# A change to a kernel

A Trainium2 kernel in raw Bass. Each change is traced through the code before it is run; then its result is given, and at the end why.

## The inputs

From the reference program:

~~~python
D_MODEL = 1024
BATCH = 1
SEQ = 512
DEPTH = 1
HEAD_DIM = 64
DSA_HEADS = 8
DIFF_HEADS = 4
DIFF_DIM = 64
IDX_HEADS = 8
IDX_DIM = 64
TOPK_MAX = 256
D_FF = 4 * D_MODEL
ROPE_THETA = 10000.0
EPS = 1e-6
Q_BLOCK = 128
NEG = -1e30
DSA_W = DSA_HEADS * HEAD_DIM
DIFF_W = DIFF_HEADS * 2 * DIFF_DIM
MIX_W = DSA_W + DIFF_W
IN_SIZES = (DSA_W, DSA_W, DSA_W,
            IDX_HEADS * IDX_DIM, IDX_DIM, IDX_HEADS,
            DIFF_W, DIFF_W, DIFF_W)
IN_COLS = int(sum(IN_SIZES))
SPLIT_POINTS = tuple(int(v) for v in np.cumsum(IN_SIZES)[:-1])
f32 = jnp.float32
N_HEADS_ATTN = 8
N_KV_HEADS = 2
HEAD_DIM_ATTN = 64
ATTN_GROUP = N_HEADS_ATTN // N_KV_HEADS
WINDOW = 128
ATTN_BLOCK = WINDOW
N_REL_BUCKETS = 32
REL_MAX_DISTANCE = 128
N_HEADS_MLSTM = 4
HEAD_DIM_MLSTM = 128
MLSTM_CHUNK = 64
CONV_WIDTH = 5
ATTN_Q_W = N_HEADS_ATTN * HEAD_DIM_ATTN
ATTN_KV_W = N_KV_HEADS * HEAD_DIM_ATTN
MLSTM_W = N_HEADS_MLSTM * HEAD_DIM_MLSTM
MLSTM_GATE_W = 2 * 2 * N_HEADS_MLSTM
def setup_inputs(seed=0):
    out = dict(first_inputs(seed))
    for name, value in second_inputs(seed + 1).items():
        if name != "x":
            out[name + "_2"] = value
    return out
def setup_inputs(seed=0):
    import zlib
    import numpy as np
    out = dict(_drawn_inputs(seed))
    spreads = {}
    factors = {'g_post_mix': 2.721,
     'g_pre_mlp': 2.857,
     'g_post_mlp': 2.903,
     'lambda_q1': 8.0,
     'norm1_g_2': 8.0,
     'attn_q_gain_2': 8.0,
     'attn_k_gain_2': 8.0,
     'attn_sink_2': 8.0,
     'rel_bias_table_2': 2.926,
     'mlstm_conv_b_2': 64.0,
     'mlstm_out_gain_2': 8.0,
     'merge_b_2': 8.0,
     'norm2_g_2': 4.714,
     'b_router_group_2': 5.27,
     'b_router_expert_2': 7.163}
    for name, (base, spread) in spreads.items():
        noise = np.random.default_rng([zlib.crc32(name.encode()), seed]).standard_normal(out[name].shape)
        drawn = base * np.exp(spread * noise) if base else spread * noise
        out[name] = __import__('jax').numpy.asarray(drawn.astype(out[name].dtype))
    for name, factor in factors.items():
        out[name] = (out[name] * factor).astype(out[name].dtype)
    return out
~~~

## The kernel

This version passes the check below. Parts that the changes do not touch are left out, as marked.

~~~python
import math
from contextlib import ExitStack
import numpy as np
import concourse.bass as bass
from concourse import mybir
F32 = mybir.dt.float32
I32 = mybir.dt.int32
ALU = mybir.AluOpType
ACT = mybir.ActivationFunctionType
AX = mybir.AxisListType
P = 128
D = 1024
SEQ = 512
NT = SEQ // P
KT = D // P
HD = 64
D_FF = 4 * D
FT = D_FF // P
EPS = 1e-6
NEG = -1e30
LOWEST = -3.0e38
TAKEN = -3.4e38
TOPK = 128
IDX_SCALE = (8 ** -0.5) * (64 ** -0.5)
LAM_INIT = 0.8 - 0.6 * math.exp(-0.3 * 0)
CONV = 5
DM = 128
MROWS = 36
NE, NG, EPG = 32, 4, 8
BLK = 64
NBLK = -(-SEQ // BLK)
N_SMALL = 15
MAXJOBS = 2 * SEQ // BLK
TURN = 5
ROUND = 1.5 * 2.0 ** 23
FIXED = 4
DOUBLE_AT = (6, 12, 18, 24)
DOUBLES = len(DOUBLE_AT)
STATIC = NE + DOUBLES
BLOCKS = STATIC + MAXJOBS + 2
def block_order():
    plain = iter(range(FIXED + DOUBLES, NE))
    order = []
    for q in range(NE):
        if q in DOUBLE_AT:
            t = DOUBLE_AT.index(q)
            order += [(q, FIXED + t), (q, NE + t)]
        else:
# ... lines 49 to 55 stand in the diff
    ctx = ExitStack()
    with ctx:
        def sb(name, shape, dt=F32):
            return ctx.enter_context(nc.sbuf_tensor(name, shape, dt))
        def sem(name):
            return ctx.enter_context(nc.semaphore(name))
        ps = ctx.enter_context(nc.psum_tensor("ps", [P, 8, 512], F32))
        W = sb("W", [P, 8 * 4096 + 8 * 516])
        ring = [W[:, s * 4096:(s + 1) * 4096] for s in range(2)]
        R = W[:, 2 * 4096:6 * 4096]
        x = W[:, 6 * 4096:7 * 4096].rearrange("p (i d) -> p i d", i=NT)
        hT = W[:, 7 * 4096:8 * 4096].rearrange("p (k t) -> p k t", k=KT)
        mix = sb("mix", [P, NT, D])
        yT = sb("yT", [P, KT, SEQ])
        cbuf = W[:, 8 * 4096:]
        def in_w(n):
            return W[:, n * 4096:(n + 1) * 4096]
        PIECES = [in_w(3), in_w(4), in_w(5), in_w(0), in_w(1), in_w(2),
                  yT[:, :, :].rearrange("p a b -> p (a b)"), in_w(8), mix[:, :, :].rearrange("p a b -> p (a b)"),
                  in_w(7), in_w(6)]
        N_PIECES = len(PIECES)
        def weights(m):
            return PIECES[m % N_PIECES].rearrange("p (k n) -> p k n", k=4 if m % 3 == 2 else 8)
        stage = sb("stage", [P, 2, D])
        smb = sb("smb", [P, 4, 512])
        ptb = sb("ptb", [P, 2, 512])
        gb = sb("gb", [P, D])
        ident = sb("ident", [P, P])
        cmask = sb("cmask", [P, 512])
        fmask = sb("fmask", [P, P])
        rope = yT[:, 0:2, :]
        ones = sb("ones", [P, P])
        gcol = sb("gcol", [P, 7, 8])
        small = sb("small", [P, 640])
        cur = [0]
        def col(n):
            a = cur[0]
            cur[0] += n
            assert cur[0] <= 640
            return small[:, a:a + n]
        ss, std, rstd = col(16), col(16), col(16)
        ssy, stdy, rsty = col(8), col(8), col(8)
        mx, nm, den, es = col(96), col(96), col(96), col(32)
        hss, hstd, hrs = col(32), col(32), col(32)
        lamv = col(8)
        epsc = col(1)
        first_scale = col(2)
        row_gain = col(KT)
        m8 = col(8)
        wi = sb("wi", [P, NT, 8])
        wi_rows = smb[64:72, 0, :]
        lam_in = cbuf[:, 0:4 * HD].rearrange("p (n d) -> p n d", n=4)
# ... lines 108 to 219 left out
        def work(*shape):
            n = int(np.prod(shape))
# ... lines 222 to 225 left out
            names = "abc"[:len(shape)]
            if len(shape) == 1:
                return v
            return v.rearrange(f"p ({' '.join(names)}) -> p {' '.join(names)}", **dict(zip(names, shape)))
        r_place = work(8)
        r_gm, r_low, r_v1, r_v2, r_dv, r_x2 = (work(NT) for _ in range(6))
        r_gd, r_ge, r_eq4, r_hg = (work(NT, NG) for _ in range(4))
        r_e, r_e2, r_eq8, r_h1, r_h2 = (work(NT, EPG) for _ in range(5))
# ... lines 234 to 236 left out
        r_two, r_jobs, r_near, r_far = (work(NE) for _ in range(4))
        r_one, r_ord, r_neg, r_move = (work(NE - FIXED) for _ in range(4))
# ... lines 239 to 281 left out
        x_load = [sem(f"x_load{i}") for i in range(NT)]
        small_load = sem("small_load")
        gb_load = sem("gb_load")
        gain_load, vecs_done, vecs_taken, first_taken = sem("gain_load"), sem("vecs_done"), sem("vecs_taken"), sem("first_taken")
        ring_load = [sem(f"ring_load{s}") for s in range(2)]
        branch_load, aside_load = sem("branch_load"), sem("aside_load")
        up_prod, up_kept, up_read, u_out = sem("up_prod"), sem("up_kept"), sem("up_read"), sem("u_out")
        w_sums, t_sums = sem("w_sums"), sem("t_sums")
        down_prod, down_kept, down_read = sem("down_prod"), sem("down_kept"), sem("down_read")
        dv = sem("dv")
        ac = sem("ac")
        sumsq_done, std_done = sem("sumsq_done"), sem("std_done")
        turn_src, turn_done, turn_evac = sem("turn_src"), sem("turn_done"), sem("turn_evac")
        proj_done = sem("proj_done")
        swap_done, rope_done = sem("swap_done"), sem("rope_done")
        val_done, wi_done, ki_dup = sem("val_done"), sem("wi_done"), sem("ki_dup")
        idx_done, relu_done, comb_done = sem("idx_done"), sem("relu_done"), sem("comb_done")
        lam_dot, lam_exp = sem("lam_dot"), sem("lam_exp")
        score_done, masked, negmax = sem("score_done"), sem("masked"), sem("negmax")
        exp_done, prob_ready = sem("exp_done"), sem("prob_ready")
        probT_done, pt_ready, pv_done = sem("probT_done"), sem("pt_ready"), sem("pv_done")
        o_sq, o_ss, o_std, o_evac = sem("o_sq"), sem("o_ss"), sem("o_std"), sem("o_evac")
        y_done, x_ready = sem("y_done"), sem("x_ready")
        ysumsq, ystd = sem("ysumsq"), sem("ystd")
        gates_raw, gate_abs, gate_rows = sem("gates_raw"), sem("gate_abs"), sem("gate_rows")
        conv_in, conv_done, qk_ready = sem("conv_in"), sem("conv_done"), sem("qk_ready")
        vone_done = sem("vone_done")
        vext_done, va2_done, sig_done = sem("vext_done"), sem("va2_done"), sem("sig_done")
        sq_done, ssb_done, hstd_done, qkn_done, kdup_done = (
            sem("sq_done"), sem("ssb_done"), sem("hstd_done"), sem("qkn_done"), sem("kdup_done"))
        btab_done, bline_ready, bline_store, bias_load = (
            sem("btab_done"), sem("bline_ready"), sem("bline_store"), sem("bias_load"))
        onehot_load = sem("onehot_load")
        grow_done, grow_evac, scan_done, gcol_done, acol_ready, em_ready = (
            sem("grow_done"), sem("grow_evac"), sem("scan_done"), sem("gcol_done"), sem("acol_ready"),
            sem("em_ready"))
        mb_done, nmd_done, wexp_done, qk_done, sw_done, num_done, hsum_done = (
            sem("mb_done"), sem("nmd_done"), sem("wexp_done"), sem("qk_done"), sem("sw_done"),
            sem("num_done"), sem("hsum_done"))
        mnorm_done = sem("mnorm_done")
        gate_sig, u_done = sem("gate_sig"), sem("u_done")
        gate_prod, gate_kept, gate_read = sem("gate_prod"), sem("gate_kept"), sem("gate_read")
        logits_done, r_exp, route_act = sem("logits_done"), sem("r_exp"), sem("route_act")
        h_store = [sem(f"h_store{s}") for s in range(2)]
        sel_ready, rank_done, slots_ready = sem("sel_ready"), sem("rank_done"), sem("slots_ready")
        wr_load, wr_scaled, masks_ready = sem("wr_load"), sem("wr_scaled"), sem("masks_ready")
        last_taken, first_ready, first_cols, first_copy = sem("last_taken"), sem("first_ready"), sem("first_cols"), sem("first_copy")
        root_ready, row_scaled = sem("root_ready"), sem("row_scaled")
        table_cols, table_rows = sem("table_cols"), sem("table_rows")
        fetches = sem("fetches")
        idT_done, ids_ready, job_ready = sem("idT_done"), sem("ids_ready"), sem("job_ready")
        piece_load = [sem(f"piece_load{p}") for p in range(N_PIECES)]
# ... lines 334 to 340 stand in the diff
        ov = {n: sem(f"over_{n}") for n in ("wa", "wb", "wd", "half_free")}
        out_store = sem("out_store")
        ASIDE = -1
        G1 = [("rope", 0, c, qiT[:, c, :]) for c in range(4)]
        G1 += [("ki", 1, 0, kiT), ("rope", ASIDE, 0, qdT[:, 0, :])]
        G1 += [("wi", ASIDE, 0, None)]
        N_IDX_FROM = len(G1)
        G1 += [("rope", ASIDE, c, qdT[:, c, :]) for c in range(1, 4)]
        G1 += [("rope", 2, c, kdT[:, c, :]) for c in range(4)]
        G1 += [("val", 3, i, vd[:, i, :]) for i in range(NT)]
        BESIDE1 = len(G1)
        for chunk, dst in ((4, qaT), (5, kaT)):
            G1 += [("rope", chunk, c, dst[:, c, :]) for c in range(4)]
        G1 += [("val", 6, i, va[:, i, :]) for i in range(NT)]
        def bank1(g):
            return 4 + g % 4 if g < BESIDE1 else 4 + g % 2
        def count1(g, kinds):
            return sum(G1[n][0] in kinds for n in range(g + 1))
        def piece(a):
            return (BESIDE1 + a // 2, a % 2) if a < 24 else None
        def group_over(a):
            return piece(a)[0] if a >= 0 and piece(a) and piece(a)[1] else None
        b = C_P2
        G2 = [("vm", b, i) for i in range(NT)]
        C_GATES = b + 1
        G2 += [("knorm", b + 1, 0), ("va2", b + 1, 0), ("va2", b + 1, 1)]
        G2 += [("qnorm", b + 2, c) for c in range(4)]
        BESIDE = len(G2)
        G2 += [("conv", b + 3, c) for c in range(4)] + [("conv", b + 4, c) for c in range(4)]
        G2 += [("om", b + 5, c) for c in range(4)]
        def bank2(g):
            n = g - len(G1)
            return 4 + n % 4 if n < BESIDE else 4 + (n + 1) % 2
        IDX = [(i, h) for i in range(1, NT) for h in range(8)]
        def idx_part(g):
            n = 4 * (g - N_IDX_FROM)
            return list(enumerate(IDX))[n:n + 4] if n >= 0 else []
        diffs, topks = [], []
        for i in range(NT):
            w = (i + 1) * P
            cm = cmask[:, 512 - w:512]
            for h in range(4):
                maps = [(qdT[64 * c:64 * c + 64, h, i * P:(i + 1) * P], kdT[64 * c:64 * c + 64, h, 0:w], cm)
                        for c in range(2)]
                diffs.append(dict(maps=maps, w=w, k0=0, v=vd, vc=(h * P, (h + 1) * P), oc=(h * P, (h + 1) * P),
                                  kind="diff", tile=i, h=h, g=i, dc=16 * i + 2 * h, last=h == 3, scale=HD ** -0.5))
            for h in range(8):
                r = 64 * (h % 2)
                m = cm if i == 0 else dmask[:, i - 1, 0:w]
                topks.append(dict(maps=[(qaT[r:r + 64, h // 2, i * P:(i + 1) * P], kaT[r:r + 64, h // 2, 0:w], m)],
                                  w=w, g=NT + i, kind="topk", tile=i, h=h, dc=16 * i + 8 + h, last=h == 7, scale=HD ** -0.5))
# ... lines 392 to 416 left out
        def whole(a):
            return [n for n, part in beside(a) if part == 1]
# ... lines 419 to 423 left out
        for half in range(2):
# ... lines 425 to 431 left out
        UP_ORDER += [(c, name) for c in range(2, 8) for name in PRODUCTS]
        DOWN_ORDER = [(n, name) for n in range(6) for name in PRODUCTS]
        DOWN_ORDER += [(n, name) for n in (6, 7) for name in PRODUCTS[:5]]
        DOWN_ORDER += [(n, name) for name in PRODUCTS[5:] for n in (6, 7)]
        def up_count(c, name):
            return UP_ORDER.index((c, name)) + 1
        def down_count(n, name):
            return DOWN_ORDER.index((n, name)) + 1
        def up_view(c):
            if c < 2:
                return R[:, 4096 * (3 - c):4096 * (4 - c)].rearrange("p (k n) -> p k n", k=KT)
            return ring_view(C_UP + c, KT, 512)
        for q in range(8):
            chunk_done[C_UP + q] = (up_prod, up_count(q, "P4"))
            chunk_done[C_DOWN + q] = (down_prod, down_count(q, "P4" if q != 6 else "P3"))
        READ_BY = dict(P2=1, P6=2, P3=4, P7=5, P5=6, P4=7)
        def up_bank(c, name):
            return (7 * c + PRODUCTS.index(name)) % 8
        def up_bank_free(c, name):
            p = PRODUCTS.index(name)
            if p == 0:
                return up_read, 7 * (c - 1)
            if p == 1:
                return up_kept, c + 2
            return up_read, 7 * (c - 1) + READ_BY[PRODUCTS[p - 1]]
        GATE_READ = dict(P2=1, P6=2, P3=4, P7=5, P4=7)
        def gate_bank(n):
            return 5 if n < 14 else 4 + (n - 14) % 4
        DOWN_BANK = dict(P1=0, P2=1, P5=2, P6=3, P3=4, P7=5, P4=6)
        T_PRE, T_MIX, T_MLP, T_N1, T_BR, T_N2 = range(6)
        NORM = {T_PRE: 0, T_MLP: 1, T_N1: 2, T_N2: 3}
        def turn_bank(n, i, half):
            if n in (T_MIX, T_MLP):
                return 2 + half
            if n == T_PRE:
                return (2 * i + half) % 7
            if n == T_BR:
                return i
            return (2 * i + half) % 4
        TURNS1 = [(T_MIX, 0), (T_MIX, 1), (T_MIX, 2), (T_MLP, 0), (T_MIX, 3), (T_MLP, 1), (T_MLP, 2), (T_MLP, 3)]
        def turned_by(n, i):
            if n in (T_MIX, T_MLP):
                return 8 + sum(len(turned_halves(a)) for a, _ in TURNS1[:TURNS1.index((n, i)) + 1])
            return {T_PRE: 0, T_N1: 20, T_BR: 28, T_N2: 32}[n] + len(turned_halves(n)) * (i + 1)
        def turned_halves(n):
            return (1,) if n in (T_MIX, T_BR) else (0, 1)
        def out_bank(i):
            return 0 if i == 2 else 4
        def last_of(q):
            return max(n for n, (r, _) in enumerate(ORDER) if r == q)
        REUSED = NE - 2
# ... lines 483 to 489 stand in the diff
        assert STATIC % 2 == 0
        block = ctx.enter_context(nc.Block())
        @block.sync
        def _(sp):
            for i in range(NT):
                sp.dma_start(x[:, i, :], io["x"][0, i * P:(i + 1) * P, :]).then_inc(x_load[i], 16)
            def load(c, src):
                if c >= 2:
                    sp.wait_ge(*chunk_done[c - 2])
                k, n = src.shape[1], src.shape[2]
                dst = kv_view(c) if c == C_GATES else ring_view(c, k, n)
                sp.dma_start(dst, src).then_inc(ring_load[c % 2], 16)
            def up_cols(at):
                return io["w_up"][0][:, at].rearrange("(k p) c -> p k c", p=P)
            for c in range(2):
                load(c, chunks[c])
            def bcast(src):
                return src.partition_broadcast(P)
            smalls = []
            def small_in(dst, src):
                smalls.append(dst)
                sp.dma_start(dst, src, allow_slow_non_contiguous=True).then_inc(small_load, 16)
            for n, name in enumerate(("lambda_q1", "lambda_k1", "lambda_q2", "lambda_k2")):
                small_in(lam_in[:, n, :], bcast(io[name][0]))
            small_in(rope[:, 0, :], io["rope_cos"])
            small_in(rope[:, 1, :], io["rope_sin"])
            small_in(gateb[:, :], bcast(io["mlstm_gate_b_2"][0].rearrange("a b c -> (a b c)")))
            small_in(sink[:, :], bcast(io["attn_sink_2"][0]))
            for h in range(2):
                small_in(gqk[64 * h:64 * h + 64, 0:1], io["attn_q_gain_2"][0].rearrange("(p o) -> p o", o=1))
                small_in(gqk[64 * h:64 * h + 64, 1:2], io["attn_k_gain_2"][0].rearrange("(p o) -> p o", o=1))
            small_in(btab[:, :], io["rel_bias_table_2"])
            small_in(br[:, 0:NG], bcast(io["b_router_group_2"][0]))
            small_in(br[:, NG:NG + NE], bcast(io["b_router_expert_2"][0]))
            assert len(smalls) == N_SMALL, len(smalls)
            sp.dma_start(onehot, io["bucket_onehot"]).then_inc(onehot_load, 16)
            sp.dma_start(wmask, io["window_mask"]).then_inc(onehot_load, 16)
            sp.dma_start(qd_w, cols_of(w1, QD, 512)).then_inc(aside_load, 16)
            for c in range(2, C_UP):
                load(c, chunks[c])
            for n in range(2):
                sp.wait_ge(ring_load[(C_UP + n) % 2], 16 * ((C_UP + n) // 2))
                sp.wait_ge(y_done, n + 1)
                sp.dma_start(up_view(n), up_cols(slice(n * 512, (n + 1) * 512))).then_inc(ring_load[(C_UP + n) % 2], 16)
            for n in range(2, 8):
                if n < 4:
                    sp.wait_ge(ring_load[(C_UP + n) % 2], 16 * ((C_UP + n) // 2))
                sp.wait_ge(*chunk_done[C_WO + n - 2 if n < 4 else C_UP + n - 2])
                sp.dma_start(up_view(n), up_cols(slice(n * 512, (n + 1) * 512))).then_inc(ring_load[(C_UP + n) % 2], 16)
            for n in range(8):
                half, q = n // 4, n % 4
# ... lines 541 to 548 left out
                for br_ in range(2):
                    load(C_MERGE + 2 * half + br_, cols_of(w2, MG + D * br_ + 512 * half, 512))
            names = ("w_expert_gate_2", "w_expert_up_2", "w_expert_down_2")
            source = [io[nm_].rearrange("l e (p k) n -> (l e) p k n", p=P) for nm_ in names]
            by_place = [io[nm_].rearrange("l e (k p) n -> (l e) p k n", p=P) for nm_ in names]
            def fixed(m):
                src = by_place if m // 3 < 2 and m % 3 < 2 else source
                sp.dma_start(weights(m), src[m % 3][m // 3]).then_inc(piece_load[m], 16)
            for half in range(2):
                c = C_MERGE + 4 + half
                sp.wait_ge(*chunk_done[c - 2])
                if half:
                    sp.wait_ge(y_done, 9)
                cols = slice(half * 512, (half + 1) * 512)
                wa = ring[c % 2][:, 0:2048].rearrange("p (k n) -> p k n", k=4)
                wm = ring[c % 2][:, 2048:4096].rearrange("p (k n) -> p k n", k=4)
                for kv, sm in enumerate((ring_load[c % 2], branch_load)):
                    sp.dma_start(wa[64 * kv:64 * kv + 64], io["w_branch_attn_2"][0][256 * kv:256 * kv + 256, cols]
                                 .rearrange("(g d) c -> d g c", d=HD)).then_inc(sm, 16)
                sp.dma_start(wm, io["w_branch_mlstm_2"][0][:, cols].rearrange("(k p) c -> p k c", p=P)
                             ).then_inc(branch_load, 16)
                if half == 0:
                    sp.wait_ge(turn_evac, turned_by(T_BR, NT - 1))
                    fixed(0)
                    sp.wait_ge(gate_read, 28)
                    fixed(1)
                    fixed(2)
            for half in range(2):
                load(C_WO2 + half, cols_of(io["w_out_2"][0], 512 * half, 512))
            sp.wait_ge(y_done, 18 + 2 * WO.index("M4"))
            fixed(6)
            sp.wait_ge(w_sums, 85)
            sp.wait_ge(y_done, 18 + 2 * WO.index("M5"))
            fixed(3)
            fixed(4)
            sp.wait_ge(t_sums, 45)
            sp.wait_ge(y_done, 18 + 2 * WO.index("M3"))
            fixed(7)
            sp.wait_ge(y_done, 18 + 2 * WO.index("M7"))
            fixed(5)
            for i in range(NT):
                sp.wait_ge(x_ready, WO_FINAL[i])
                sp.dma_start(out[0, i * P:(i + 1) * P, :], x[:, i, :]).then_inc(out_store, 16)
            sp.wait_ge(y_done, 18 + 2 * WO.index("M6"))
            fixed(8)
            sp.wait_ge(logits_done, 5)
            fixed(9)
            sp.wait_ge(row_scaled, NT)
            sp.wait_ge(out_store, 16 * NT)
            sp.wait_ge(first_cols, 2)
            fixed(10)
# ... lines 600 to 607 stand in the diff
            half_of(SPLIT[0], SPLIT[0] // 3, 0).then_inc(piece_load[SPLIT[0] % N_PIECES], 16)
            sp.wait_ge(job_ready, 1)
            which = expert_at(FIXED)
            half_of(SPLIT[1], which, 0).then_inc(piece_load[SPLIT[1] % N_PIECES], 16)
# ... lines 612 to 629 stand in the diff
                    which = sp.value_load(jobs[0:1, bass.ds(j, 1)], min_val=0, max_val=NE - 1)
                    sp.wait_ge(ov["half_free"], j + 1)
                    for half, nm_ in enumerate(("wa", "wb")):
                        if half:
                            sp.wait_ge(ex["gu"], j + STATIC)
                        ks = slice(4 * half, 4 * half + 4)
                        for q in range(2):
                            sp.dma_start(again[q][:, ks, :], source[q][which][:, ks, :]).then_inc(ov[nm_], 16)
                    sp.wait_ge(ex["down"], j + STATIC)
                    sp.dma_start(again[2], source[2][which]).then_inc(ov["wd"], 16)
                sp.wait_ge(rows_out, n * 16 + 16 * STATIC)
                sp.sem_inc(fetches, 1)
            sp.wait_ge(rows_out, 16 * STATIC)
            sp.wait_ge(out_store, 16 * NT)
        @block.gpsimd
        def _(pool):
            step = [0]
            def then(ins):
                step[0] += 1
                ins.then_inc(zero_ready, 1)
                pool.wait_ge(zero_ready, step[0])
            pool.memset(epsc[:, :], EPS).then_inc(const_ready, 1)
            for t, v in ((ident, 0.0), (cmask, 0.0), (fmask, 0.0), (ones, 0.0)):
                then(pool.memset(t[:, :], v))
            then(pool.affine_select(out=ident[:, :], in_=ident[:, :], compare_op=ALU.not_equal, fill=1.0,
                                    base=0, pattern=[[-1, P]], channel_multiplier=1))
            then(pool.affine_select(out=cmask[:, 384:512], in_=cmask[:, 384:512], compare_op=ALU.is_ge, fill=NEG,
                                    base=0, pattern=[[-1, P]], channel_multiplier=1))
            then(pool.affine_select(out=fmask[:, :], in_=fmask[:, :], compare_op=ALU.is_ge, fill=NEG,
                                    base=0, pattern=[[1, P]], channel_multiplier=-1))
            for r in range(2):
                then(pool.memset(ones[64 * r:64 * r + 64, 64 * r:64 * r + 64], 1.0))
            then(pool.iota(iti[:, :], pattern=[[1, P]], base=0, channel_multiplier=0))
            then(pool.tensor_copy(iot[:, 0:BLK + 1], iti[:, 0:BLK + 1]))
            pool.tensor_copy(iot[:, BLK + 1 + TURN:], iti[:, 1:BLK + 1 - TURN])
            then(pool.tensor_copy(iot[:, BLK + 1:BLK + 1 + TURN], iti[:, BLK + 1 - TURN:BLK + 1]))
            then(pool.iota(iti[:, 0:2 * NT], pattern=[[P, 2 * NT]], base=-2 * SEQ, channel_multiplier=1))
            then(pool.tensor_copy(tokid[:, :, :].rearrange("p c i -> p (c i)"), iti[:, 0:2 * NT]))
            pool.memset(gcol[:, 1, 0:4], 1.0).then_inc(const_ready, 1)
            pool.wait_ge(turn_evac, 8)
            pool.dma_start(gb[:, :], io["g_post_mix"].partition_broadcast(P).rearrange("p o d -> p (o d)")).then_inc(gb_load, 16)
            pool.wait_ge(bline_ready, 1)
            pool.dma_start(l_dram, bline.unsqueeze(1).broadcast_to([8, P, 512])).then_inc(bline_store, 16)
            pool.wait_ge(x_ready, 4)
            pool.dma_start(gb[:, :], io["g_post_mlp"].partition_broadcast(P).rearrange("p o d -> p (o d)")).then_inc(gb_load, 16)
            pool.wait_ge(x_ready, 8)
            pool.wait_ge(bline_store, 16)
            skew = bass.AP(tensor=l_dram.tensor, offset=P - 1, ap=[[511, P], [P * 512, 8], [1, 3 * P]])
            pool.dma_start(bias, skew).then_inc(bias_load, 16)
            then(pool.memset(yT[0:MROWS, 0:6, :], 0.0))
            then(pool.memset(one_row, 1.0))
# ... lines 681 to 754 left out
            def fetch(n, s, turned):
                if turned > 0:
                    pool.wait_ge(ex["xt"], turned)
# ... lines 758 to 764 left out
            def spread(n):
# ... lines 766 to 771 left out
                pool.wait_ge(ex["ys"], n + 1)
# ... lines 773 to 787 left out
            with pool.If(n > 0):
                with pool.Fori(0, n) as j:
                    pool.wait_ge(ex["xt"], j + STATIC)
# ... lines 791 to 793 left out
                    pool.wait_ge(ex["ys"], j + (STATIC + 1))
# ... lines 795 to 799 left out
        def _(pe):
# ... lines 801 to 846 left out
            def dense1(g, parts):
                kind, c, j, _ = G1[g]
# ... lines 849 to 855 left out
                for part in parts:
                    if part == 0:
# ... lines 858 to 861 left out
                    for k in range(4 * part, 4 * part + 4):
# ... lines 863 to 869 left out
                    if part == 1:
# ... lines 871 to 896 left out
            def token_part(c, lhs, i, bank, part):
                use_chunk(c)
                if part == 0:
                    take(bank)
                for k in range(4 * part, 4 * part + 4):
                    ins = pe.matmul(ps[:, bank, :], lhs[:, k, i * P:(i + 1) * P], ring_view(c, KT, 512)[:, k, :],
                                    start=(k == 0), stop=(k == 7))
                if part:
                    ydone[0] += 1
                    ins.then_inc(y_done, 1)
            def out_part(i, half, part):
                if (half, part) == (0, 0):
                    pe.wait_ge(o_evac, NT + i + 1)
                    pe.wait_ge(turn_evac, turned_by(T_MIX, i))
                token_part(C_WO + half, hT, i, out_bank(i) + half, part)
                if part:
                    free_when[out_bank(i) + half] = (x_ready, i + 1) if i else (up_kept, half + 1)
            def scores(step):
                for un in step:
                    for c, (q, k, _) in enumerate(un["maps"]):
# ... lines 917 to 951 left out
            for a in range(N_STEPS + 3):
# ... lines 953 to 960 left out
                if piece(a):
                    g, part = piece(a)
                    dense1(g, (part,))
# ... lines 964 to 971 left out
            for part in range(2):
                out_part(2, 0, part)
            turn(T_MIX, [3])
            for part in range(2):
                out_part(2, 1, part)
            turn(T_MLP, [1])
            for half in range(2):
                for part in range(2):
                    out_part(3, half, part)
# ... lines 981 to 1062 left out
            for part in (down_lower, down_p7, down_p4):
                for n in (6, 7):
                    part(n)
# ... lines 1066 to 1176 left out
            def window_pairs():
                def scores(p):
                    if p < 4:
                        pe.wait_ge(qkn_done, 2 + p)
                    for un in PAIRS[p]:
                        m = un["m"]
                        q, k, _ = un["maps"][0]
# ... lines 1184 to 1205 left out
                for a in range(len(PAIRS) + 3):
# ... lines 1207 to 1212 left out
                    for n, part in beside(a):
                        dense(n, (part,))
# ... lines 1215 to 1330 left out
            def logits(i):
# ... lines 1332 to 1340 left out
                for k in range(4):
                    for part in range(2):
                        n = nall if part else 64
                        ins = pe.matmul(ps[64 * part:64 * part + n, bank, 0:P], wr[:, 4 * part + k, 0:n],
                                        hT[:, 4 * part + k, i * P:(i + 1) * P], start=(k == 0), stop=(k == 3))
# ... lines 1346 to 1358 left out
            for _ in range(6):
# ... lines 1360 to 1385 left out
            ins.then_inc(idT_done, 1)
            def turn_tables():
                pe.wait_ge(first_copy, 3)
                pe.wait_ge(table_cols, 1)
                for n in range(2):
                    ins = pe.transpose(ps[:, 3, P * (n + 1):P * (n + 2)], r_col[:, n:n + 1].broadcast_to([P, P]), ident[:, :])
                ins.then_inc(table_rows, 1)
            def all_slots():
                for c in range(2):
                    pe.wait_ge(slots_ready, c + 1)
                    for n in range(NT * c, NT * (c + 1)):
                        ins = pe.matmul(ps[0:BLK, 7, 0:2 * BLOCKS], place_hot[:, n, :], tok_weight[:, n, :],
                                        start=(n == 0), stop=(n == 2 * NT - 1))
                ins.then_inc(idT_done, 1)
            def turn_tokens(s):
                for k in range(KT):
                    ins = pe.transpose(ps[:, k // 4, (k % 4) * 96:(k % 4 + 1) * 96], xs[0:96, s, k * P:(k + 1) * P], ident[0:96, 0:96])
                ins.then_inc(ex["xt"], 1)
            def gate_up(s, w, ks=range(KT)):
                for k in ks:
                    for part in range(2):
                        ins = pe.matmul(ps[64 * part:64 * part + 64, 2, :], xsT[s][:, k, :], w[part][:, k, :],
                                        start=(k == 0), stop=(k == KT - 1))
                if KT - 1 in ks:
                    ins.then_inc(ex["gu"], 1)
                return ins
            def turn_hidden():
                for k in range(4):
                    ins = pe.matmul(ps[:, 6, 64 * k:64 * k + 64], hid[:, k * P:(k + 1) * P], ident[64:128, 64:128],
                                    start=True, stop=True, is_transpose=(k > 0))
                ins.then_inc(ex["ht"], 1)
            def down(w):
                for k in range(4):
                    for half in range(2):
                        ins = pe.matmul(ps[64 * half:64 * half + 64, 4, :], hidT[:, k, :],
                                        w[:, k, half * 512:(half + 1) * 512], start=(k == 0), stop=(k == 3))
                ins.then_inc(ex["down"], 1)
            def turn_rows(n):
                pe.wait_ge(ex["hid"], n + 1)
                turn_hidden()
            def block_down(n):
                q, _ = ORDER[n]
                pe.wait_ge(ex["hT"], n + 1)
                pe.wait_ge(*loaded(3 * q + 2))
                if n:
                    pe.wait_ge(ex["ys"], n)
                down(weights(3 * q + 2))
            for n, (q, _) in enumerate(ORDER):
                s = n % 2
                if n:
                    pe.wait_ge(ex["xT"], n + 1)
# ... lines 1437 to 1458 stand in the diff
                if 1 < n < STATIC - 1:
                    block_down(n - 1)
                if n == 0:
                    for _ in range(8):
                        pe.matmul(ps[:, 0, 0:P], ident[:, :], ident[:, :], start=True, stop=True)
                    pe.wait_ge(ex["xT"], 2)
                turn_rows(n)
                if n == 0 or n >= STATIC - 2:
                    block_down(n)
                if n == 0:
                    all_slots()
            pe.wait_ge(job_ready, 1)
            n = pe.value_load(njobs[0:1, 0:1], min_val=0, max_val=MAXJOBS)
            with pe.If(n > 0):
                with pe.Fori(0, n) as j:
                    pe.wait_ge(ex["xT"], j + (STATIC + 1))
                    pe.wait_ge(ov["wa"], j * 32 + 32)
                    gate_up(0, again, range(4)).then_inc(ov["half_free"], 1)
                    pe.wait_ge(ov["wb"], j * 32 + 32)
                    gate_up(0, again, range(4, KT))
                    pe.wait_ge(gather[0], j * 16 + (8 * STATIC + 16))
                    turn_tokens(0)
                    turn_rows(j + STATIC)
                    pe.wait_ge(ex["hT"], j + (STATIC + 1))
                    pe.wait_ge(ov["wd"], j * 16 + 16)
                    pe.wait_ge(last_rows, 1)
                    pe.wait_ge(ex["ys"], j + STATIC)
                    down(again[2])
        @block.scalar
        def _(act):
            steps = [0]
            def then(ins):
                steps[0] += 1
                ins.then_inc(ac, 1)
                act.wait_ge(ac, steps[0])
            def sumsq(tmp, src, out_col, done, n_done):
                act.activation(tmp, src, ACT.Square, accum_out=out_col).then_inc(done, 1)
                act.wait_ge(done, n_done)
            def norm(n, i):
                q = 4 * NORM[n] + i
                if n == T_PRE:
                    act.wait_ge(x_load[i], 32 if i == 1 else 16)
                else:
                    act.wait_ge(x_ready, WO_FINAL[i] if n == T_N2 else {T_MLP: 0, T_N1: 4}[n] + i + 1)
                sumsq(scratch if n == T_MLP else ptb[:, :, :], x[:, i, :].rearrange("p (a b) -> p a b", a=2), ss[:, q:q + 1], sumsq_done, q + 1)
                act.activation(std[:, q:q + 1], ss[:, q:q + 1], ACT.Sqrt, bias=epsc[:, 0:1], scale=1.0 / D
                               ).then_inc(std_done, 1)
            def y_norm(e, i):
                q = 4 * e + i
                if e == 0:
                    act.wait_ge(y_done, 2 * i + 2)
# ... lines 1510 to 1521 left out
            for name, pattern in VECS[1:]:
                src = io[name][0].rearrange(pattern, p=P)
                act.dma_start(vec_rows[row:row + src.shape[0], :], src).then_inc(gain_load, 16)
                row += src.shape[0]
# ... lines 1526 to 1538 left out
            def dense1(g):
                kind, _, _, dst = G1[g]
# ... lines 1541 to 1643 left out
            def dense(n):
                nonlocal qn
                kind, _, c = G2[n]
# ... lines 1647 to 1693 left out
            def window_pairs():
# ... lines 1695 to 1713 left out
                for a in range(len(PAIRS) + 3):
# ... lines 1715 to 1718 left out
                    for n in whole(a):
# ... lines 1720 to 1755 left out
            for r in range(8):
                if r < 7:
                    weights_out(r + 1)
                for _ in range(1 + r % 2):
# ... lines 1760 to 1833 left out
            act.wait_ge(ex["xT"], 1)
# ... lines 1835 to 1837 left out
            ins.then_inc(ex["xT"], 1)
# ... lines 1839 to 1841 left out
            def hidden_silu(n, scale=None):
                act.wait_ge(ex["gu"], n)
                if scale is None:
                    act.activation(sgate, ps[0:64, 2, :], ACT.Silu).then_inc(ex["silu"], 1)
                else:
                    act.activation(sgate, ps[0:64, 2, :], ACT.Silu, scale=scale).then_inc(ex["silu"], 1)
            def rows(n, s, shared=False):
                act.wait_ge(ex["down"], n)
# ... lines 1850 to 1852 left out
                ins.then_inc(ex["ys"], 1)
# ... lines 1854 to 1870 left out
        def _(dve):
# ... lines 1872 to 1876 left out
            def bc(col_, n):
                return col_.unsqueeze(len(col_.shape)).broadcast_to(list(col_.shape) + [n])
# ... lines 1879 to 1961 left out
            def dense1(g):
                kind, _, _, dst = G1[g]
# ... lines 1964 to 1977 left out
            for g in range(BESIDE1):
# ... lines 1979 to 2002 left out
                if g >= N_IDX_FROM + 2:
                    for _ in range(4 if G1[g][0] == "val" else 2 if g == 9 else 3):
# ... lines 2005 to 2021 left out
            def scores(step):
                for un in step:
                    w = un["w"]
                    for c, (_, _, mask) in enumerate(un["maps"]):
# ... lines 2026 to 2148 left out
            for _ in weight_sums_up(0):
# ... lines 2150 to 2168 left out
            for c in range(8):
# ... lines 2170 to 2207 left out
                for _ in following:
# ... lines 2209 to 2272 left out
            def dense(n):
                nonlocal qn
                kind, _, c = G2[n]
# ... lines 2276 to 2337 left out
            def window_pairs():
# ... lines 2339 to 2352 left out
                for a in range(len(PAIRS) + 3):
# ... lines 2354 to 2357 left out
                    if a:
                        for n in whole(a - 1):
# ... lines 2360 to 2435 left out
            for r in range(8):
# ... lines 2437 to 2441 left out
                for _ in range(1 + r % 2):
# ... lines 2443 to 2612 left out
            first_rows(1).then_inc(ex["xT"], 1)
# ... lines 2614 to 2629 left out
            def turned_tokens(s, n):
                dve.wait_ge(ex["xt"], n)
# ... lines 2632 to 2635 left out
                ins.then_inc(ex["xT"], 1)
            def hidden(e, weight):
                dve.wait_ge(ex["silu"], e + 1)
                dve.wait_ge(ex["gu"], e + 1)
                dve.scalar_tensor_tensor(out=hid.rearrange("r (k p) -> r p k", k=4), in0=sgate.rearrange("r (p k) -> r p k", k=4),
                                         scalar=weight, in1=ps[64:128, 2, :].rearrange("r (p k) -> r p k", k=4),
                                         op0=ALU.mult, op1=ALU.mult).then_inc(ex["hid"], 1)
            def turned_hidden(n):
                dve.wait_ge(ex["ht"], n)
                dve.tensor_copy(hidT, ps[:, 6, 0:256].rearrange("p (k t) -> p k t", k=4)).then_inc(ex["hT"], 1)
# ... lines 2646 to 2656 left out
            for n, (_, b) in enumerate(ORDER):
# ... lines 2658 to 2664 left out
            dve.wait_ge(ex["down"], STATIC)
# ... lines 2666 to 2693 left out
def kernel(**inputs):
# ... lines 2695 to 2699 left out
    for name, a in {**given, **shape_constants()}.items():
        arrays[f"in_{name}"] = a
        io[name] = nc.dram_tensor(f"in_{name}", a.shape, mybir.dt.from_np(a.dtype), kind="ExternalInput").ap()
# ... lines 2703 to 2706 left out
~~~

## The check

Each version is built for the chip and then run in the instruction-level simulator with its race detector on. The run must end, and the outputs must be finite and agree with the reference within bounds. A version can fail by a data race, a semaphore race, a deadlock, NaN or inf, wrong values, a read of memory that it has not written, or a refusal by the build. The simulator fills memory that was never written with NaN and refuses most reads of bytes that still belong to an earlier tile.

## Change 1, to the kernel above

~~~diff
--- before.py
+++ after.py
@@ -49,7 +49,8 @@
             order.append((q, q if q < FIXED else next(plain)))
     return order
 ORDER = block_order()
-HALVED = (NE - 2, NE - 1)
+QUARTERED = (NE - 1,)
+PARTS = 4
 QA, KA, VA, QI, KI, WI, QD, KD, VD = 0, 512, 1024, 1536, 2048, 2112, 2120, 2632, 3144
 QA2, KVA2, QM, KM, VM, OM, GM, MG = 0, 512, 768, 1280, 1792, 2304, 2816, 2832
 def build(nc, io, out):
@@ -334,7 +335,7 @@
         first_half = sem("first_half")
         gather = [sem(f"gather{s}") for s in range(2)]
         rows_out, last_rows = sem("rows_out"), sem("last_rows")
-        half_load = {q: [sem(f"half_load{q}_{h}") for h in range(2)] for q in HALVED}
+        part_load = {q: [sem(f"part_load{q}_{h}") for h in range(PARTS)] for q in QUARTERED}
         idcol_ready = sem("idcol_ready")
         EXPERT = ("xt", "xT", "gu", "silu", "hid", "ht", "hT", "down", "ys")
         ex = {n: sem(f"ex_{n}") for n in EXPERT}
@@ -483,7 +484,7 @@
         again = [weights(3 * REUSED + j) for j in range(3)]
         SPLIT = (N_PIECES, N_PIECES + 1)
         def loaded(m):
-            return piece_load[m % N_PIECES], 16 * (m // N_PIECES + 1 + (m >= N_PIECES and m % N_PIECES < 2))
+            return piece_load[m % N_PIECES], 16 * (m // N_PIECES + 1 + (m >= N_PIECES and m % N_PIECES in (0, 1, 3, 4, 6, 7)))
         def given_up(m):
             q, j = divmod(m - N_PIECES, 3)
             return ex["down" if j == 2 else "gu"], last_of(q) + 1
@@ -600,8 +601,8 @@
             def expert_at(q):
                 at = next(b for r, b in ORDER if r == q) - FIXED
                 return sp.value_load(placed[0:1, at:at + 1], min_val=0, max_val=NE - 1)
-            def half_of(m, which, half):
-                k = weights(m).shape[1] // 2
+            def half_of(m, which, half, of=2):
+                k = weights(m).shape[1] // of
                 ks = slice(k * half, k * (half + 1))
                 return sp.dma_start(weights(m)[:, ks, :], source[m % 3][which][:, ks, :])
             sp.wait_ge(first_half, 1)
@@ -612,18 +613,31 @@
             sp.wait_ge(ex["gu"], 1)
             half_of(SPLIT[0], SPLIT[0] // 3, 1).then_inc(piece_load[SPLIT[0] % N_PIECES], 16)
             half_of(SPLIT[1], which, 1).then_inc(piece_load[SPLIT[1] % N_PIECES], 16)
-            for m in range(SPLIT[-1] + 1, 3 * NE):
+            def whole(m, which):
+                sp.wait_ge(*given_up(m))
+                sp.dma_start(weights(m), source[m % 3][which]).then_inc(piece_load[m % N_PIECES], 16)
+            whole(13, which)
+            for n in (1, 2):
+                m = N_PIECES + 3 * n
+                later = expert_at((m + 1) // 3) if (m + 1) % 3 == 0 else which
+                for half in range(2):
+                    sp.wait_ge(*((ex["gu"], n + 1) if half else (first_half, n + 1)))
+                    for g, of in ((m, which), (m + 1, later)):
+                        half_of(g, of, half).then_inc(piece_load[g % N_PIECES], 16)
+                which = later
+                whole(m + 2, which)
+            for m in range(N_PIECES + 9, 3 * NE):
                 q, j = divmod(m, 3)
                 if j == 0:
                     which = expert_at(q)
-                sp.wait_ge(*given_up(m))
-                if q not in HALVED or j == 2:
-                    sp.dma_start(weights(m), source[j][which]).then_inc(piece_load[m % N_PIECES], 16)
+                if q not in QUARTERED or j == 2:
+                    whole(m, which)
                 elif j == 0:
+                    sp.wait_ge(*given_up(m))
                     sp.wait_ge(*given_up(m + 1))
-                    for half in range(2):
+                    for part in range(PARTS):
                         for g in range(2):
-                            half_of(m + g, which, half).then_inc(half_load[q][half], 16)
+                            half_of(m + g, which, part, PARTS).then_inc(part_load[q][part], 16)
             n = sp.value_load(njobs[0:1, 0:1], min_val=0, max_val=MAXJOBS)
             with sp.If(n > 0):
                 with sp.Fori(0, n) as j:
@@ -1437,22 +1451,28 @@
                 else:
                     pe.wait_ge(first_ready, 3)
                 w = [weights(3 * q), weights(3 * q + 1)]
-                if q not in HALVED:
+                if q not in QUARTERED:
                     pe.wait_ge(*loaded(3 * q))
                     pe.wait_ge(*loaded(3 * q + 1))
+                    half_done = gate_up(s, w, range(4))
                 else:
-                    pe.wait_ge(half_load[q][0], 32)
-                half_done = gate_up(s, w, range(4))
+                    for part in range(2):
+                        pe.wait_ge(part_load[q][part], 32)
+                        half_done = gate_up(s, w, range(2 * part, 2 * part + 2))
+                if n <= 2:
+                    half_done.then_inc(first_half, 1)
                 if n == 0:
-                    half_done.then_inc(first_half, 1)
                     turn_first(1)
                     turn_tables()
                     pe.wait_ge(ex["xT"], 1)
                 if n == last_of(REUSED):
                     half_done.then_inc(ov["half_free"], 1)
-                if q in HALVED:
-                    pe.wait_ge(half_load[q][1], 32)
-                gate_up(s, w, range(4, KT))
+                if q not in QUARTERED:
+                    gate_up(s, w, range(4, KT))
+                else:
+                    for part in range(2, PARTS):
+                        pe.wait_ge(part_load[q][part], 32)
+                        gate_up(s, w, range(2 * part, 2 * part + 2))
                 if n:
                     pe.wait_ge(gather[1 - s], 16 * ((n + 1) // 2))
                     turn_tokens(1 - s)
~~~

### Trace

1. Hunks in order.
 - `HALVED = (30, 31)` becomes `QUARTERED = (31,)`, `PARTS = 4`.
 - `half_load` (2×2 semaphores) becomes `part_load` (1×4); the number of semaphores stays the same.
 - `loaded` adds one extra 16 for pieces 0, 1, 3, 4, 6, 7 instead of 0, 1.
 - `half_of` takes a divisor `of`.
 - The sync loader: m=13 by `whole`, m=14..19 by a new loop with halves, m=20..95 by the old loop, with quarters for expert 31.
 - PE: expert 31 in four parts, expert 30 on `loaded`, `first_half` incremented for n=0, 1, 2.

2. Which bytes do the new halves overwrite? `N_PIECES` is 11, so piece = m mod 11.
 - Trip n=1: m=14 (expert 4 down) goes to piece 3, held by m=3 (expert 1 gate). m+1=15 (expert 5 gate) goes to piece 4, held by m=4 (expert 1 up). m+2=16 (expert 5 up) goes to piece 5, held by m=5 (expert 1 down).
 - Trip n=2: m=17 goes to piece 6 (m=6), 18 to piece 7 (m=7), 19 to piece 8 (m=8), all expert 2.
 - `DOUBLE_AT` starts at 6, so ORDER[1] and ORDER[2] are experts 1 and 2, and n of the loader is n of the PE loop.

3. Do the half ranges match what the PE has finished reading? `weights(14)` is [P,4,1024]; half 0 is k 0..1, columns 0..2047. `weights(15)` is [P,8,512]; half 0 is k 0..3, columns 0..2047. The PE's `gate_up(s, w, range(4))` reads k 0..3 of both 8×512 views, also columns 0..2047 of each piece. The returned `ins` is k=3, part=1, the last matmul of the half. The Trainium skill's TensorE page says matmuls start and complete in program order, so its increment means that all eight matmuls are done. Half 1 covers columns 2048..4095 and waits `ex["gu"]` >= n+1, raised by the k=7 matmul of the same n. The ranges match.

4. Can `first_half` reach 2 or 3 too early? Sync waits 1 before the SPLIT half, then 2 and 3. The PE does `if n <= 2: half_done.then_inc(first_half, 1)`, once each at n=0, 1, 2, and the old increment inside `if n == 0` is removed. Value 2 therefore comes only after n=1's half and 3 only after n=2's, from one in-order engine. `range(4)` lacks KT-1, so that instruction carries no `ex["gu"]` increment as well. At n=34 `half_free` is attached instead, and 34 > 2. No double count arises.

5. Do the load totals agree with `loaded`?
 - Piece 3: m=3 gives 16, m=14's halves give 16+16, total 48. `loaded(14)` = 16·(1+1+1) = 48. `loaded(25)` = 64, and m=25 adds 16.
 - Pieces 4, 6, 7 behave alike: 15, 17, 18 wait 48.
 - Piece 2: m=13 whole, `loaded(13)` = 32. Piece 5, m=16: 32. Piece 8, m=19: 32.
 - First generation: `loaded(3)` = 16, guarded by `m >= N_PIECES`.
 - Every wait is the full total of what has been issued. The next generation is issued only after the PE consumed the former one, so no partial count of a later DMA can meet it. The skill's warning about two DMAs sharing one semaphore applies to waits below the total; here 48 needs both halves whole.

6. Expert 30 used to go through `half_load`; who raises `piece_load` now? m=90 and 91 take the branch `if q not in QUARTERED or j == 2`, which calls `whole`. Piece 2: m=2, 13, ..., 90 is nine loads, 144; `loaded(90)` = 16·(8+1) = 144. Piece 3: nine loads plus the extra half, 160; `loaded(91)` = 160. m=92, piece 4: 160 both ways. m=95, piece 7: 160 both ways. m=93 and 94 (pieces 5 and 6) raise `part_load` and are the last tenants. No stale constant is left.

7. Expert 31's quarters: k = 8//4 = 2, so part p loads k 2p..2p+1 of both pieces, 16+16 = 32 into `part_load[31][p]`. The PE waits 32 on parts 0 and 1 with `range(2*part, 2*part+2)`, then on parts 2 and 3. k=0 carries `start`, k=7 carries `stop` and the `gu` increment, once. The writes wait `given_up(93)` = divmod(82,3) = (27,1), `gu`, and `given_up(94)` = (27,2), `down`. Piece 5's former tenant is m=82 (expert 27 up) and piece 6's is m=83 (expert 27 down), so both are covered.

8. Does the expert index stay right? m=13 uses `which` = `expert_at(4)`. At m=14, (15)%3 == 0, so `later = expert_at(5)`; the pairs are (14, expert 4) and (15, expert 5). Then `which = later` and `whole(16, which)` is expert 5. At m=17: (17, expert 5), (18, `expert_at(6)`), `whole(19)` expert 6. The old loop resumes at m=20, q=6, j=2, still with expert 6. The name `of` in the loop is passed positionally as `which`, and `half` as `half`, with the divisor defaulting to 2. All correct.

9. Is `placed` read before it is written? `expert_at(5)` now runs after `down` >= 1 rather than after `gu` >= 2, and `expert_at(6)` after `down` >= 2. The printed wait is `job_ready` >= 1, which precedes `expert_at(FIXED)` and every later call. The writer of `placed` is in left-out lines; nothing printed shows a later writer.

10. Deadlock? Sync's new order of waits is `down` 1, `first_half` 2, `gu` 2, `down` 2, `first_half` 3, `gu` 3, `down` 3, `gu` 4. `down` 2 comes from `block_down(1)` inside PE n=2, which needs experts 1 and 2 only, all fixed loads. `down` 3 comes in n=3, which needs m=9, 10 and 8, fixed too. At n=4 the PE needs 12 and 13 (released by `gu` 1 and `down` 1) and `block_down(3)` needs m=11. At n=5 it needs 15 and 16, released by `gu` 2 and `down` 2. Late: m=91 waits `down` >= last_of(26)+1 = 31, from `block_down(30)` in n=31, which uses earlier loads. Formerly m=90 waited on this too, so nothing tightens. No cycle.

11. The overflow loop reuses `again` = m 90..92. It writes the first halves of pieces 2 and 3 after `half_free` >= 1, raised by n=34's k=3 matmul, and that instruction now follows the full `loaded(90)` and `loaded(91)` waits. The second halves wait `gu` >= 36. Both orders hold.

12. Weighing: counts, ranges, experts and waits close on printed lines. The riskiest new access is the half 0 write of m=14 and 15 over expert 1's weights while the PE still reads their upper halves. It is closed by `half_done.then_inc(first_half, 1)` together with the disjoint column ranges. The remaining doubt is the unseen writer of `placed` and any unseen wait on `first_half` or `piece_load`. The forecast is a pass.

Verdict before the run: it passes the check (chance of passing: 90 in 100).

### Result

The version passed the check.

## Why change 1 passed

A near version failed with a data race:

~~~text
RaceCondition: Single-core race (core 0)
READ(W) without proper synchronization with prior op WRITE(W) that updates part_load31_1 to 16, but this READ only waited on part_load31_1 >= 0. The prior op is SDMA packets on HWDGE queue of SP (qSPDynamicHW) engines 0,1,2,3,4,5,6,7,8,9,10,11,12,13,14,15 (#171 on engine 0).
Prior Instruction I-748 :  SP DMACopy out=[dt.float32@W_set+9216:[[36896, 128], [1, 1024]], R64[SP_bcreg0_lo:SP_bcreg0_hi]] in=[dt.float32@in_w_expert_gate_2_set:R[SP_tmp_746][[4096, 128], [1, 1024]], R64[SP_bcreg0_lo:SP_bcreg0_hi]] queue=qSPDynamicHW mode=Copy oob_is_err=True cce_op=AluOpType.bypass single_packet=False ant_dge_precooked=True  update:S[part_load31_1]+=16
[cut]
~~~

From that version to this one (the hunks that bear on the fault; 3 others are left out):

~~~diff
--- before.py
+++ after.py
@@ -1453,10 +1452,12 @@
                     pe.wait_ge(first_ready, 3)
                 w = [weights(3 * q), weights(3 * q + 1)]
-                if q not in HALVED:
+                if q not in QUARTERED:
                     pe.wait_ge(*loaded(3 * q))
                     pe.wait_ge(*loaded(3 * q + 1))
+                    half_done = gate_up(s, w, range(4))
                 else:
-                    pe.wait_ge(half_load[q][0], 32)
-                half_done = gate_up(s, w, range(4))
+                    for part in range(2):
+                        pe.wait_ge(part_load[q][part], 32)
+                        half_done = gate_up(s, w, range(2 * part, 2 * part + 2))
                 if n <= 2:
                     half_done.then_inc(first_half, 1)
@@ -1467,11 +1468,10 @@
                 if n == last_of(REUSED):
                     half_done.then_inc(ov["half_free"], 1)
-                for part in range(1, parts_of(q)) if q in HALVED else ():
-                    k = KT // parts_of(q)
-                    pe.wait_ge(half_load[q][part], 32)
-                    if k * part >= 4:
-                        gate_up(s, w, range(k * part, k * part + k))
-                if q not in HALVED:
+                if q not in QUARTERED:
                     gate_up(s, w, range(4, KT))
+                else:
+                    for part in range(2, PARTS):
+                        pe.wait_ge(part_load[q][part], 32)
+                        gate_up(s, w, range(2 * part, 2 * part + 2))
                 if n:
                     pe.wait_ge(gather[1 - s], 16 * ((n + 1) // 2))
~~~

Expert 31's gate and up weights arrive in four DMA pairs, part p covering k 2p to 2p+1, each pair counted to 32 on its own `part_load[31][p]`. The code's rule for these weights is that a matmul over a k range waits for that range's own semaphore first. This version keeps it: `pe.wait_ge(part_load[q][part], 32)` stands directly before `gate_up(s, w, range(2 * part, 2 * part + 2))`, for parts 0 and 1 and again for 2 and 3.

The near version waited only for `half_load[q][0]` and then ran `gate_up(s, w, range(4))`, so k 2 and 3 were read without part 1. Its wait for part 1 came later, and `if k * part >= 4` (2 * 1 = 2) skipped any matmul there.

The message fits exactly. I-748 writes W+9216 for 1024 columns and updates part_load31_1. Piece 93 mod 11 = 5 is `in_w(2)`, columns 8192 to 12287, so 9216 is k 2 to 3 of the gate. The read "only waited on part_load31_1 >= 0". The printed part of the message, which is cut, does not name the reading instruction; by the code it is likely a matmul of that `range(4)`.

The DMA page supports the rule: only a DMA's full increment says that its data has landed.

On a chip. No chip run of this version is shown, and a pass in the simulator leaves that open.

The trace in hindsight. The forecast was right. Step 7 decides it: it pairs each quarter with its own wait of 32 before the matmuls on those k, exactly what the near version lacked, though step 12 ranks the half 0 write of m=14 and 15 as riskier.

Step 5 has one false reason: "The next generation is issued only after the PE consumed the former one". Half 0 of m=14 is issued at `first_half` 2, when only k 0 to 3 of the former tenant are consumed, as step 3 says. Its conclusion stands, since the PE had already passed the wait for 16 and the next wait, 48, needs both halves.

Step 9 rested on left-out lines for the writer of `placed`; the pass settles that doubt for the simulated run.

To carry over. When a load is split into more parts, each with its own semaphore, check that every matmul's k range is preceded by waits on all the parts that hold it, since a wait placed after the read protects nothing.
